# A change to a kernel

A Trainium2 kernel in raw Bass. Each change is traced through the code before it is run; then its result is given, and at the end why.

## The inputs

From the reference program:

~~~python
D_MODEL = 1024
BATCH = 1
SEQ = 256
DEPTH = 1
CTX_LEN = 256
GRID_W = 64
MIX_W = D_MODEL
F_W = MIX_W // 2
F_GROUPS = 4
F_GROUP_W = F_W // F_GROUPS
DN_W = MIX_W - F_W
DN_HEADS = 4
DK = DN_W // DN_HEADS
DV = DN_W // DN_HEADS
QK_W = DN_HEADS * DK
V_W = DN_HEADS * DV
CONV_CH = 2 * QK_W + V_W
W_IN = F_W + CONV_CH + V_W + 4 * DN_HEADS
CONV_K = 3
CHUNK = 64
N_GROUPS = 4
EXPERTS_PER_GROUP = 8
N_EXPERTS = N_GROUPS * EXPERTS_PER_GROUP
TOP_K = 2
D_EXPERT = D_MODEL // 2
MOE_BLOCK = 128
EPS = 1e-6
DEPTH_2 = 2
N_MEM = 256
ROPE_THETA = 500000.0
Q_BLOCK = 128
MLA_HEADS = 8
MLA_NOPE = 64
MLA_ROPE = 32
MLA_V = 64
MLA_Q_LORA = 384
MLA_KV_LORA = 256
SGU_GROUPS = 4
SGU_GROUP_DIM = 64
SGU_WIDTH = SGU_GROUPS * SGU_GROUP_DIM
SGU_CHUNK = 128
DIFF_HEADS = 4
DIFF_QK_DIM = 32
DIFF_V_DIM = 2 * DIFF_QK_DIM
DIFF_ROT = (2 * DIFF_QK_DIM) // 4 // 2
MIX_WIDTH = MLA_HEADS * MLA_V + SGU_WIDTH + DIFF_HEADS * DIFF_V_DIM
P_CQ = MLA_Q_LORA
P_CKV = MLA_KV_LORA
P_KR = MLA_ROPE
def setup_inputs(seed=0):
    out = dict(first_inputs(seed))
    for name, value in second_inputs(seed + 1).items():
        if name != "x":
            out[name + "_2"] = value
    return out
def setup_inputs(seed=0):
    import zlib
    import numpy as np
    out = dict(_drawn_inputs(seed))
    spreads = {}
    factors = {'c_ctx': 3.241,
     'b_mod': 3.002,
     'norm1_g': 4.751,
     'onorm_g': 5.153,
     'norm2_g': 4.104,
     'b_group': 34.559,
     'b_router': 6.402,
     'mla_cq_g_2': 8.0,
     'mla_ckv_g_2': 4.325,
     'diff_lam_k1_2': 3.22,
     'diff_lam_k2_2': 3.563,
     'ffn_conv_b_2': 5.746,
     'sgu_norm_g_2': 3.955,
     'sgu_b_s_2': 4.087,
     'diff_sub_g_2': 3.681}
    for name, (base, spread) in spreads.items():
        noise = np.random.default_rng([zlib.crc32(name.encode()), seed]).standard_normal(out[name].shape)
        drawn = base * np.exp(spread * noise) if base else spread * noise
        out[name] = jnp.asarray(drawn.astype(out[name].dtype))
    for name, factor in factors.items():
        out[name] = (out[name] * factor).astype(out[name].dtype)
    return out
~~~

## The kernel

This version passes the check below. Parts that the changes do not touch are left out, as marked.

~~~python
from contextlib import ExitStack
import concourse.bass as bass
from concourse import mybir
F32 = mybir.dt.float32
I32 = mybir.dt.int32
ALU = mybir.AluOpType
ACT = mybir.ActivationFunctionType
AX = mybir.AxisListType
P = 128
D = 1024
T = 256
TT = T // P
KC = D // P
EPS = 1e-6
H1 = 4
NEXP, NGRP, EPG = 32, 4, 8
DFF = 2816
GRID_R, GRID_W = 4, 64
PW = GRID_W + 2
SLOT = 2048
SLOTS = 12
NEG = -1.0e30
BLK = 32
MLA_H, MLA_D, MLA_R = 8, 96, 32
DIFF_H = 4
XH = 4
N_FREQ = 24
LAYERS = 2
SLOTN = 64
TSLOT = SLOTN // TT
PAIRS = NEXP // 2
FFN_PAIRS = DFF // 256
LATE = 9
UP_SUMS = 2 * (FFN_PAIRS - 1)
W_SUMS, SUMS_AT = UP_SUMS + 15 + FFN_PAIRS, {"win": 0, "mix": 5, "q": 8, "mem": 11, "ffn": 14}
W_JOINS, JOINS_AT = UP_SUMS + 14, {"win": 0, "mix": 4, "q": 6, "mem": 8, "ffn": 10, "down": 10 + UP_SUMS}
Y_SUMS, Y_AT = 18, {"win": 0, "mix": 4, "q": 8, "mem": 10, "ffn": 14}
QUADS = PAIRS // 2
XSLOTS = 3
# ... lines 40 to 45 stand in the diff
BASE = 4
N_FIRST = 9 * KC + 16 * KC + 9 * 12
S_MOE = S_EXP * NEXP
S_KV = QUADS
S_LAYER = 8 + 2 + 1 + 4 + 4 + 4 + 3 * FFN_PAIRS
S_LATE = S_PRE + S_MOE + S_KV
S_ALL = S_LATE + 8 + LAYERS * S_LAYER
def offsets(sizes):
    at, out = 0, {}
    for name, n in sizes:
        out[name] = (at, n)
        at += n
    return out, at
PAR_1 = [("c", 2 * KC), ("bmod", 6 * KC), ("norm1", KC), ("wgates", KC * 16), ("conv", 9 * 12),
         ("norm2", KC), ("final", KC), ("onorm", 1), ("wroute", KC * 36)]
PAR_L = [("mix_pre", KC), ("mix_post", KC), ("cq", 3), ("ckv", 2), ("mem_pre", KC), ("mem_post", KC),
         ("mem_kv", KC), ("ffn_pre", KC), ("ffn_post", KC), ("fconv", 3 * 44), ("fbias", 44), ("sgu_b", 4)]
PAR, N_PAR = offsets(PAR_1 + [(f"{n}{l}", k) for l in range(LAYERS) for n, k in PAR_L])
ROW_1 = [("alog", 8), ("dtb", 8), ("bgroup", 4), ("brouter", 32)]
ROW_L = [("sgu_g", 256), ("sub_g", 64), ("lam", 128)]
ROW, N_ROW = offsets(ROW_1 + [(f"{n}{l}", k) for l in range(LAYERS) for n, k in ROW_L])
CST, N_CST = offsets([("ident", P), ("ones", P), ("selg", 16), ("invf", N_FREQ), ("cum0", P), ("cum1", P),
                      ("dftc", 2 * P), ("first4", 4), ("first8", 8), ("iota", TSLOT)])
def constants():
    import numpy as np
    c = np.zeros((P, N_CST), np.float32)
    def put(name, a):
        o, n = CST[name]
        c[:, o:o + n] = np.asarray(a, np.float64).reshape(P, n)
    i, j = np.arange(P)[None, :], np.arange(P)[:, None]
    put("ident", i == j)
    put("ones", np.ones((P, P)))
    put("cum0", j <= i)
    put("cum1", j >= i)
    put("selg", j % 32 == np.arange(16)[None, :])
    t = np.arange(T)
    ang = 2 * np.pi * ((t[:, None] * t[None, :]) % T) / T
    s = 1.0 / np.sqrt(T * P)
    dft = np.concatenate([np.cos(ang) * s, np.sin(ang) * s], 1).reshape(TT, P, 2 * T).transpose(1, 0, 2)
    t = np.arange(P)
# ... lines 86 to 94 left out
def trunk_kernel(nc, stream, par_d, row_d, cst_d, dft_d, xc_d, mem_d, pos_d, sguw_d, out_d):
    ctx = ExitStack()
    with ctx:
# ... lines 98 to 111 left out
        ps = ctx.enter_context(nc.psum_tensor("ps", [P, 8, 512], F32))
        def view(t, at, *dims):
# ... lines 114 to 119 left out
            elif len(dims) == 3:
# ... lines 121 to 131 left out
        ident, ones = C("ident"), C("ones")
# ... lines 133 to 141 left out
        def bank(b, *dims):
            n = 1
            for d in dims:
                n *= d
            k = -(-n // 512)
            v = ps[:, b:b + k, :].rearrange("p a b -> p (a b)")[:, 0:n]
            if len(dims) == 2:
                v = v.rearrange("p (a b) -> p a b", a=dims[0])
            elif len(dims) == 3:
                v = v.rearrange("p (a b c) -> p a b c", a=dims[0], b=dims[1])
            return v
        def over(a, shape, axis=1):
            return a.unsqueeze(axis).to_broadcast(shape)
        def wA(s, c, half, kc=KC):
            n = SLOT // kc
            return ring[:, s % SLOTS, c * n + half * P:c * n + half * P + P]
        def wB(s, c, lo, n, kc=KC, width=None):
            w = width or SLOT // kc
            return ring[:, s % SLOTS, c * w + lo:c * w + lo + n]
        mods = S(6 * KC, 2)
        mulxc = S(KC, 2)
        mul2 = S(KC)
        beta = S(2, 4, H1)
        gt = S(2, 4, H1)
        gc = S(2, 4, H1)
        eg = S(2, 4, H1)
        ed = S(2, 4, H1)
        et = S(2, 4, H1)
        ngc, neg_eg, bed = S(2, 4, H1), S(2, 4, H1), S(2, 4, H1)
        rk, rq, rqe = S(4, H1), S(TT, H1), S(2, TT, H1)
        osum = S(TT, H1)
        cvec, rst = S(36), S(TT)
        gtmp, gtmp2 = S(4, 8), S(4, 8)
        nega = S(8)
        posf = S(TT)
        ang, angk, cosx, sinx = S(TT, N_FREQ), S(TT, N_FREQ), S(TT, N_FREQ), S(TT, N_FREQ)
        logits = S(TT, 36)
        r4a, r4b, r8a, r8b, r8c = S(TT, 4), S(TT, 4), S(TT, 8), S(TT, 8), S(TT, 8)
        elp = S(TT, 32)
        r1v = S(7, TT)
        comb, routed, rank_next = S(TT, 32), S(TT, 32), S(TT, 36)
        rank = rank_next[:, :, 0:32]
        load, rounds_f = S(32), S(4)
        graw = S(4, 16)
# ... lines 186 to 191 stand in the diff
        ctxT = A(0, KC, T)
        gate_w = [par[:, PAR["wgates"][0] + 16 * c:PAR["wgates"][0] + 16 * c + 32] for c in range(KC)]
        grow = A(18080, 2 * T)
        krow = A(0, 2 * T)
        hA = A(2048, KC, 2 * T)
        sqA = A(12960, KC, 2 * T)
        rsA = A(17056, 2 * T)
        silu_c = A(19104, KC, 32)
        modrow_a, modrow_b = [[A(at + T * k, T) for k in range(2)] for at in (17568, 7168)]
        padx = A(6144, 12, (GRID_R + 2) * PW)
        padc = A(10896, 8, T + 2)
        vT = A(0, H1, 2 * T)
        qT = A(12960, H1, T)
        kT = A(13984, H1, 2 * T)
        zT = A(16032, H1, T)
        ft = A(17056, TT, 512)
        catF, oT = A(18080, H1, T), A(17056, H1, T)
        sqq = A(6144, H1, T)
        dftG = A(7728, 2, 2 * T)
        bR, bS = A(7728, 2, H1, P), A(9312, 2, H1, P)
        bV2, bV = A(0, 2, H1, P), A(1024, 2, H1, P)
        vtok = A(10896, 4, H1, P)
        ktok = A(19456, 4, H1, P)
        sqo, otok = A(0, TT, H1, P), A(1024, TT, H1, P)
        scr = ring[:, BASE:SLOTS, :].rearrange("p a b -> p (a b)")
        def X_(at, *dims):
            return view(scr, at, *dims)
        dftT = X_(0, TT, 2 * T)
        bX = X_(1024, 32, P)
        gQ = X_(5120, 4, H1, P)
        bB, tT = X_(7168, 16, 64), X_(8192, 32, BLK)
        qE = X_(7168, 4, H1, P)
        sqk = X_(9216, H1, 2 * T)
        bY, bZ, nN = X_(9216, BLK, BLK), X_(10240, BLK, BLK), X_(9216, 32, BLK)
        flatZ = X_(10240, BLK * BLK)
        h64 = X_(9216, 2, 16, 64)
        qtok, qetok = X_(9216, TT, H1, P), X_(10240, 4, H1, P)
        tmp_s, hS = X_(11264, 256), X_(11264, 32, BLK)
        bF = X_(12288, 32, P)
# ... lines 231 to 242 left out
        rs = A(4096, 2 * T)
        h2tok = A(12160, TT, D)
# ... lines 245 to 249 left out
        ytok = A(10112, TT, D)
# ... lines 251 to 259 left out
        km0, vm0 = view(extra, 0, KC, T), view(extra, 2048, TT, D)
# ... lines 261 to 279 left out
        vm = view(ring[:, (BASE + LATE + 2) % SLOTS, :], 0, TT, D)
# ... lines 281 to 298 left out
        v_step, a_step = sem("v_step"), sem("a_step")
# ... lines 300 to 317 left out
        o_ps, o_sq, osum_ok, o_ok = [
            sem("o_" + n) for n in ("ps", "sq", "sum", "ok")]
# ... lines 320 to 331 left out
        xq_ok, xs_ps, xr_ok, xc_ok, hc_ok = [sem("norm_" + n) for n in ("sq", "sum", "root", "x", "h")]
# ... lines 333 to 375 left out
        def up_done(l, n):
            return (UP_SUMS + 1) * l + n + 2 + l // (LAYERS - 1)
# ... lines 378 to 452 left out
        def late_jobs():
            at, n = {}, KV_START
            for l in range(LAYERS):
# ... lines 456 to 460 left out
                n += 4 + (2 * sum(KV_GAP) if l == 0 else 0)
# ... lines 462 to 464 left out
        def _(pool):
            nc.gpsimd.memset(arena[:, 6144:12960], 0.0).then_inc(fill_ok, 1)
            def tt(out, a, b, op=ALU.mult):
                return nc.gpsimd.tensor_tensor(out, a, b, op)
# ... lines 469 to 514 left out
            def ffn(l):
                def third(n):
# ... lines 517 to 520 left out
                    elif 3 <= n < UP_SUMS + 3:
                        pool.wait_ge(up_ps, up_done(l, n - 3))
                    elif n >= UP_SUMS + 3:
# ... lines 524 to 542 left out
        def new_step(eng, step):
            n = [0]
            def mark(ins):
                n[0] += 1
                ins.then_inc(step, 1)
                return n[0]
            def reached(k):
                eng.wait_ge(step, k)
            def link(ins):
                reached(mark(ins))
            return link, mark, reached
# ... lines 554 to 563 left out
        def _(pe):
# ... lines 565 to 568 left out
            def mm(out, lhsT, rhs, start=True, stop=True, inc=None, tr=False, skip=False):
                if tr:
                    i = nc.tensor.transpose(out, lhsT, rhs)
                else:
                    i = nc.tensor.matmul(out, lhsT, rhs, start=start, stop=stop, skip_group_check=skip)
                if inc is not None:
                    i.then_inc(inc, 1)
                elif pend[0]:
                    i.then_inc(free2 if late[0] else free, pend[0])
                    pend[0] = 0
                return i
# ... lines 580 to 639 left out
            def idle_products(b, n):
                for _ in range(n):
                    mm(bank(b, P), ones, ident)
# ... lines 643 to 653 left out
            idle_products(2, 10)
            for i in range(4):
# ... lines 656 to 659 left out
                idle_products(2, 3)
# ... lines 661 to 700 left out
            def turns(b, src, sig):
                for hd in range(H1):
                    mm(bank(b, H1, P)[:, hd, :], src(hd), ident, tr=True, inc=sig if hd == H1 - 1 else None)
            def rows(c):
# ... lines 705 to 707 left out
                heads(3 + c % 2, lambda hd: gt[:, d, (s, s ^ 1)[d], hd:hd + 1].to_broadcast([P, P]),
# ... lines 709 to 738 left out
            idle_products(2, 4)
            pe.wait_ge(first_a, 3)
            for t in range(4):
                mm(bank(5, 16)[:, 4 * t:4 * t + 4], krow[:, tok(t)], ident[:, 0:P:32], inc=l2_ps if t == 3 else None)
# ... lines 743 to 807 left out
            idle_products(6, 12)
# ... lines 809 to 867 left out
            idle_products(2, 8)
# ... lines 869 to 963 left out
            for i, t in enumerate((1, 0)):
                pe.wait_ge(tok_ok, 6 + i + 1)
                for hd in range(H1):
                    mm(bank((2, 4)[t], H1, P)[:, hd, :], otok[:, t, hd, :], ident, tr=True,
# ... lines 968 to 974 left out
            def stats(c):
# ... lines 976 to 992 left out
                for t in range(TT):
                    mm(bank(3 + 2 * t, KC, P)[:, c, :], xm[:, c, t * P:t * P + P], ident, tr=True,
                       inc=tok_ps if c == KC - 1 else None)
            for k in range(S_OUT):
                s = arrive()
                for half in range(2):
# ... lines 999 to 1004 left out
                    elif k or half:
# ... lines 1006 to 1010 left out
            idle_products(2, 8)
# ... lines 1012 to 1038 left out
            def quad(r, i, i0, first=False):
                def quads(k, c):
                    return r * (QUADS * k) + i * k + (i0 * k + c)
                for q in range(2):
                    def at(k, c):
                        return r * (PAIRS * k) + i * (2 * k) + ((2 * i0 + q) * k + c)
                    def arrive_moe(j):
# ... lines 1046 to 1048 left out
                        elif first and q == 0:
# ... lines 1050 to 1054 left out
                    def turn_hidden():
                        pe.wait_ge(hid_ok, at(1, 1))
                        for k in range(4):
                            mm(bank(2, 4, P)[:, k, :], hid[:, k * P:k * P + P], ident, tr=True,
# ... lines 1059 to 1080 left out
                    if q == 0:
# ... lines 1082 to 1092 left out
                        for t in range(TT):
                            mm(bank(1, T)[:, t * P:t * P + P], selw[:, t].rearrange("p e n -> p (e n)"), ident, tr=True,
# ... lines 1095 to 1116 left out
                mm(bank(1, 1), ident, ident[:, 0:1])
# ... lines 1118 to 1129 left out
            mm(bank(0, 1), ident, ident[:, 0:1], inc=moe_ps)
# ... lines 1131 to 1170 left out
            def sums(k):
                for c in (0, 1, 6, 7) if k in PAIRED else range(KC):
# ... lines 1173 to 1176 left out
                    mm(bank(3, T), ones, sq[:, c, :], c == 0, c == KC - 1, xs_ps if c == KC - 1 else None)
# ... lines 1178 to 1180 left out
                    for c in range(4):
                        one, two = (mov, wt) if flip else (wt, mov)
                        mm(products(b)[:, r, :], one[:, c, :], two[:, c, :], c == 0, c == 3, inc if c == 3 else None)
                product(0, a11, src[:, 0:4, 0:P])
                product(1, a12, src[:, 4:8, 0:P])
                pe.wait_ge(wsum_ok, ready)
                product(4, a22, hsum[:, 3])
                product(5, wsum[:, 0], hsum[:, 0])
                product(2, wsum[:, 1], hsum[:, 1])
                if third is not None:
                    pe.wait_ge(third_ok, third)
                product(6, wsum[:, 2], hsum[:, 2])
                product(3, wsum[:, 3], src[:, 4:8, P:T], done)
            def out_proj(k, src, chunk_ready):
                l, o = (k - 2) // 6, (k - 2) % 6 // 2
                assert pos[0] == out_slot(l, o)
                for n in range(4):
                    s = arrive()
                    if n in (1, 2):
                        seven((5, 2)[n - 1], s, src, hs, ws[n - 1], sums_at(l, ("mix", "mem")[o], n + 1), y_sum)
                        release()
                        continue
                    for half in range(2):
                        for c in range(KC):
                            if n == 0 and half == 0:
                                chunk_ready(c)
                            mm(bank(4 + n, 2, T)[:, half, :], wA(s, c, half), src[:, c, :], c == 0, c == KC - 1,
                               y_sum if half and c == KC - 1 else None)
                    release()
            def token_squares(k):
                for c in (0, 1, 6, 7):
                    if c < 2:
                        pe.wait_ge(xp_ok, PAIRED.index(k) + 1)
                    else:
                        pe.wait_ge(xq_ok, 8 * k + c + 1)
                    for t in range(TT):
                        mm(bank(3, TT)[:, t:t + 1], sq[:, c, t * P:t * P + P], ones[:, 0:1], c == 0 and t == 0, False,
                           skip=True, inc=xs_ps if c == KC - 1 and t else None)
            def gap(k, fill, second=True):
# ... lines 1220 to 1225 stand in the diff
                    sums(k + 1)
                if fill:
                    mem_kv(KV_GAP[2])
            mem_kv(1)
            sums(0)
            mem_kv(1)
            sums(1)
            mem_kv(KV_START - 2)
            for l in range(LAYERS):
                n0 = 1 + 6 * l
                h0 = 24 * l
                q0 = LATE_JOBS[f"q{l}"]
                assert pos[0] == win_slot(l)
                for k in range(3):
                    s = arrive()
                    if k == 1:
                        seven(4, s, h, hs2, ws[0], sums_at(l, "win", 2), y_sum)
                        release()
                        continue
                    for half in range(2 if k < 2 else 1):
                        late_a(s, half, h, h0 if k == 0 and half == 0 else None)
                    if k == 2:
                        late_b(s, h, range(TT), P, 32)
                    release()
                for k in range(5):
                    s = arrive()
                    if k < 3:
                        if k:
                            pe.wait_ge(cb_ok, joins_at(l, "win", k))
                        seven((6, 4, 6)[k], s, h, hs2, ws[(1, 0, 1)[k]], sums_at(l, "win", 3 + k), y_sum, True)
                    else:
                        late_b(s, h, range(TT), 0, T)
                    release()
                    if k == 0:
                        pe.wait_ge(cq_ok, l + 1)
                        for lo, hi in ((0, 3), (3, 5)):
                            for c in range(lo, hi):
                                mm(bank(3, 2, T)[:, lo // 3, :], ones, sq[:, c, :], c == lo, c == hi - 1,
                                   cs_ps if c == 4 else None)
# ... lines 1265 to 1269 left out
                def turn(k):
# ... lines 1271 to 1273 left out
                    if k < 2:
                        for c in range(2):
                            for t in range(TT):
                                mm(bank(b, 2, T)[:, c, t * P:t * P + P],
                                   dt_[:, t, k * 256 + c * P:k * 256 + c * P + P], ident, tr=True,
                                   inc=tq_ps if c and t else None)
                    else:
                        src = qt if k < 6 else kc
                        for hh in range(2):
                            hd = 2 * ((k - 2) % 4) + hh
                            for t in range(TT):
                                mm(bank(b, 2, T)[0:MLA_D, hh, t * P:t * P + P],
                                   src[:, t, hd * MLA_D:hd * MLA_D + MLA_D], ident, tr=True,
                                   inc=tq_ps if hh and t else None)
                def scores(u):
# ... lines 1289 to 1297 left out
                    elif u < 12:
# ... lines 1299 to 1312 left out
                def turn_p(u):
# ... lines 1314 to 1316 left out
                    if u == 0:
                        idle_products(3, 7)
                    pe.wait_ge(p_ok, g + 1)
                    for kt in range(TT):
                        for t in range(TT):
                            mm(bank(3, TT, T)[:, kt, t * P:t * P + P], Pb[q][:, t, kt * P:kt * P + P], ident,
# ... lines 1323 to 1345 left out
                def turn_out(k):
                    pe.wait_ge(ot_ok, 2 * l + k + 1)
                    b = late_bank()
                    for c in range(2):
                        for t in range(TT):
                            mm(bank(b, 2, T)[:, c, t * P:t * P + P], (ob, ot)[k][:, t, c * P:c * P + P], ident, tr=True,
# ... lines 1352 to 1410 left out
                    if c == 0:
                        pe.wait_ge(o2_ev, 12 * l + 8)
                        pe.wait_ge(late_ev, ljobs[0])
                out_proj(n0 + 1, cat, heads_ready)
                mem_kv(1, within=lambda: sums(n0 + 1))
                mem_kv(KV_MIX - 1)
                assert ljobs[0] == q0
                for k in range(4):
                    s = arrive()
                    if k in (1, 2):
                        if k == 1:
                            token_squares(n0 + 2)
                        if k == 2:
                            pe.wait_ge(late_ev, ljobs[0])
                        seven((6, 0)[k - 1], s, h, hs2, wq[k - 1], sums_at(l, "q", k + 1), y_sum)
                    else:
                        if k:
                            pe.wait_ge(cb_ok, joins_at(l, "q", 2))
                        for half in range(2):
                            late_a(s, half, h, h0 + 8 if k == 0 and half == 0 else None)
                    release()
                    if k:
                        scores(11 + k)
                    if k > 1:
                        turn_p(10 + k)
                    if k > 2:
                        values(9 + k)
                scores(15)
                turn_p(14)
                values(13)
                turn_p(15)
                values(14)
                values(15)
                def mem_ready(c):
                    if c % 2 == 0:
                        pe.wait_ge(o2_ev, 12 * l + 9 + c // 2)
                out_proj(n0 + 3, cat2, mem_ready)
                gap(n0 + 3, l == 0, l + 1 < LAYERS)
                def up_first():
# ... lines 1450 to 1456 stand in the diff
                            for c in range(KC):
                                last = c == KC - 1
                                if ahead and w + half == 0:
                                    pe.wait_ge(xq_ok, 8 * (n0 + 4) + c + 1)
                                elif half == 0 and w == int(ahead):
                                    pe.wait_ge(hc_ok, h0 + 16 + c + 1)
                                mm(bank(2 + w, 2, T)[:, half, :], wA(s, c, half), (xg if ahead and w == 0 else h)[:, c, :],
                                   c == 0, last, up_ps if last and half and (w or ahead) else None)
                                if ahead and w + half == 0:
                                    mm(bank(3, T), ones, sq[:, c, :], c == 0, last, xs_ps if last else None)
                        release()
                def up(i):
                    assert pos[0] == up_slot(l, i)
                    for w in range(2):
                        s = arrive()
                        n = joins_at(l, "ffn", 2 * (i - 1) + w)
                        if i > 1:
                            pe.wait_ge(cb_ok, n - 1)
                        elif w:
                            pe.wait_ge(conv2_ok, FFN_PAIRS * l + 1)
                        at = 2 * (i - 1) + w
                        seven(2 * w, s, h, hs, wf[at % 3], sums_at(l, "ffn", at + 2), up_ps, third=third_at(l, at))
                        release()
                def down(steps):
                    slots = [arrive() for _ in steps]
                    for i, s in zip(steps, slots):
                        assert BASE + (ffn_slot(l, UP_SUMS + i)) % LATE == s
                    tail = len(steps) > 1
                    order = (2, 3, 0, 1) if steps[0] == 0 else range(4)
                    def product(i, s, r, p):
                        at = UP_SUMS + i
                        a11, a12, a21, a22 = down_blocks(ring[:, s % SLOTS, :])
                        f, fs, w = f_all[i], f_sums[i % 3], wf[at % 3]
                        wt, mov = {0: (a11, f[:, 0, 0:P]), 1: (a12, f[:, 1, 0:P]), 2: (w[:, 1], fs[:, 1]),
                                   3: (w[:, 3], f[:, 1, P:T]), 4: (a22, fs[:, 3]), 5: (w[:, 0], fs[:, 0]),
                                   6: (w[:, 2], fs[:, 2])}[r]
                        last = r == 3 and (tail or p == order[3])
                        mm(products(2 * p)[:, r, :], wt[:, p, :], mov, i == 0 and r in (0, 4), False, skip=True,
                           inc=None if not last else dn_ps if not tail else y_sum if i == steps[-1] else None)
                    def sums_ready(i):
# ... lines 1497 to 1516 left out
                gap(n0 + 5, l == 0, l + 1 < LAYERS)
        @block.scalar
        def _(act):
# ... lines 1520 to 1546 left out
            def root(dst, src, n):
                return A_(dst, src, ACT.Sqrt, scale=1.0 / n, bias=EPS)
            def norm_root(dst=rs[:, 0:T]):
                act.wait_ge(ss_ps, norms[0])
                root(dst, bank(4, T), D).then_inc(root_ok, 1)
# ... lines 1552 to 1574 left out
            for i in range(S_MOD_A):
                mod_rows(i)
                if i == 1:
                    act.wait_ge(ss_ps, 1)
                    root(rsA, bank(4, 2 * T), D).then_inc(root_ok, 1)
                elif i == 4:
                    lift(range(4))
                elif i == 6:
                    lift((4, 5))
                elif i == 7:
# ... lines 1585 to 1662 left out
            root(rk.rearrange("p t h -> p (t h)"), bank(5, 16), 1).then_inc(root_ok, 1)
# ... lines 1664 to 1698 left out
            root(rq.rearrange("p t h -> p (t h)"), bank(5, 8), 1).then_inc(root_ok, 1)
# ... lines 1700 to 1774 left out
            root(osum, osum, P).then_inc(root_ok, 1)
            act.wait_ge(moe_ps, 1)
            root(rs[:, T:2 * T], bank(3, T), D).then_inc(root_ok, 1)
# ... lines 1778 to 1781 left out
            root(rst, bank(7, TT), D).then_inc(root_ok, 1)
            act.wait_ge(gate_v, 4)
            for t in range(TT):
                act.wait_ge(tok_ps, t + 1)
                A_(h2tok[:, t, :], bank(3 + 2 * t, D), ACT.Copy, scale=rst[:, t:t + 1]).then_inc(norm_ok, 1)
# ... lines 1787 to 1789 left out
            act.wait_ge(rounds_ok, 1)
            rounds = act.value_load(rounds_i[0:1, 0:1], min_val=1, max_val=T // SLOTN)
            def quad(r, i):
                def quads(k, c):
                    return r * (QUADS * k) + i * k + c
                for q in range(2):
                    def at(k, c):
                        return r * (PAIRS * k) + i * (2 * k) + (q * k + c)
                    if q == 0:
                        act.wait_ge(kv_ps, quads(2, 1))
                        A_(km0[:, bass.ds(i, 1), :], bank(0, 1, T), ACT.Copy).then_inc(kv_ev, 1)
                    act.wait_ge(gu_ps, at(1, 1))
                    A_(sg, bank(2, 512), ACT.Silu).then_inc(sg_ok, 1)
                    if q == 0:
                        act.wait_ge(kv_ps, quads(2, 2))
                        A_(vm0[:, :, bass.ds(i * P, P)], bank(1, TT, P), ACT.Copy).then_inc(kv_ev, 1)
                    act.wait_ge(tr_ps, at(1, 1))
                    A_(hidT, bank(2, 4, P), ACT.Copy).then_inc(hidT_ok, 1)
            with act.Fori(0, rounds) as r:
                with act.Fori(0, QUADS) as i:
                    quad(r, i)
            ljobs, kvn = [0], [0]
            def late_take():
                act.wait_ge(late_ps, ljobs[0] + 1)
                ljobs[0] += 1
                return (ljobs[0] - 1) % 2
            def late_out(dst, src, fn=ACT.Copy):
                A_(dst, src, fn).then_inc(late_ev, 1)
            def evac_kv(n):
                for _ in range(n):
                    j = kvn[0]
                    kvn[0] += 1
                    b = late_take()
                    late_out(km[:, j, :] if j < 8 else vm[:, j % 2, (j // 2 - 4) * T:(j // 2 - 3) * T], bank(b, T))
            def x_squares(x_at, g=None, cs=range(KC), to=None):
                for c in cs:
                    act.wait_ge(xc_ok, x_at + c + 1)
                    if to is not None:
                        nc.scalar.mul(to[:, c, :], xT[:, c, :], g[:, c:c + 1]).then_inc(hc_ok, 1)
                    elif g is not None:
# ... lines 1830 to 1837 stand in the diff
                    for p in range(4):
                        act.wait_ge(cb_ok, joins_at(m // 3, "down", p + 1))
                        A_(sq[:, 2 * p:2 * p + 2, :], ffn_out.rearrange("p (h q) t -> p q h t", h=2)[:, p], ACT.Square)\
                            .then_inc(xq_ok, 2)
                        for c in (p, p + 4):
                            i = nc.scalar.mul(y[:, c, :], ffn_out[:, c, :], g[:, c:c + 1])
                        i.then_inc(yg_ok, 1)
                    return
                for n in range(4):
                    joined = n in (1, 2)
                    out = cb[:, 0, 2 * n - 2:2 * n, :] if joined else bank(4 + n, 2, T)
                    if joined:
                        act.wait_ge(cb_ok, joins_at(m // 3, ("mix", "mem")[m % 3], n))
                    else:
                        act.wait_ge(y_sum, y_at(m // 3, ("mix", "mem")[m % 3], n + 1))
                    A_(sq[:, 2 * n:2 * n + 2, :], out, ACT.Square).then_inc(xq_ok, 2)
                    for c in (2 * n, 2 * n + 1):
                        i = nc.scalar.mul(y[:, c, :], out[:, c % 2, :], g[:, c:c + 1])
                    i.then_inc(yg_ok, 1)
            def gap(k, x_at, fill, ahead=None):
                x_root(k)
                if fill:
                    evac_kv(KV_GAP[0])
                x_squares(x_at, ahead, range(5))
                if fill:
                    evac_kv(1)
                x_squares(x_at, ahead, range(5, KC))
                if fill:
                    evac_kv(KV_GAP[1] - 1)
                x_root(k + 1)
                if fill:
                    evac_kv(KV_GAP[2])
            x_squares(0)
            evac_kv(1)
            x_root(0)
            evac_kv(1)
            x_squares(8)
            x_root(1)
            evac_kv(KV_START - 2)
            for l in range(LAYERS):
# ... lines 1878 to 1890 left out
                root(rs[:, 0:T], bank(3, T), 384)
                root(rs[:, T:2 * T], bank(3, 2 * T)[:, T:2 * T], 256).then_inc(sm_ok, 1)
# ... lines 1893 to 1895 left out
                root(st8b, st8b, 64).then_inc(sm_ok, 1)
# ... lines 1897 to 1919 left out
                def outs(u):
# ... lines 1921 to 1924 left out
                    elif u < 12:
# ... lines 1926 to 1962 left out
                root(st8, st8, 64).then_inc(sm_ok, 1)
# ... lines 1964 to 1984 left out
                act.wait_ge(xs_ps, n0 + 3)
                root(rt, bank(3, TT), D).then_inc(xr_ok, 1)
# ... lines 1987 to 2000 left out
                gap(n0 + 3, x0 + 8, l == 0, None if l + 1 < LAYERS else PR(f"ffn_pre{l}"))
                for i in range(FFN_PAIRS):
                    f = FFN_PAIRS * l + i
                    q = i % 2
                    if i == 0:
                        act.wait_ge(up_ps, (UP_SUMS + 1) * l + 1 + l // (LAYERS - 1))
                        if l + 1 == LAYERS:
                            act.wait_ge(hc_ok, 24 * LAYERS + 1)
                    elif i > 1:
# ... lines 2010 to 2020 left out
                if l + 1 < LAYERS:
# ... lines 2022 to 2024 left out
            for n in range(2):
                act.wait_ge(xc_ok, 16 + 24 * LAYERS - 4 + 4 * n)
# ... lines 2027 to 2029 left out
        def _(dve):
            V = nc.vector
            link, mark, reached = new_step(dve, v_step)
            signal = new_signal(dve)
            MUL, ADD, SUB, MAX = ALU.mult, ALU.add, ALU.subtract, ALU.max
            def tt(out, a, b, op=MUL):
                return V.tensor_tensor(out, a, b, op)
# ... lines 2037 to 2041 left out
            def rstd(v):
                roots[0] += 1
                dve.wait_ge(root_ok, roots[0])
                link(V.reciprocal(v, v))
# ... lines 2046 to 2069 left out
            def mod_add(lo, n, banks):
                dve.wait_ge(modt_ps, lo + n)
                for k in range(2):
                    at = slice(2 * lo, 2 * (lo + n))
                    dst = mods[:, at, :].rearrange("p (m r k) v -> p m r k v", r=2, k=2)[:, :, k]
                    tt(dst, bank(banks[k], 512)[:, T:T + 2 * n].rearrange("p (m k v) -> p m k v", k=2, v=2),
                       PR("bmod")[:, at].rearrange("p (m r k) -> p m r k", r=2, k=2)[:, :, k].unsqueeze(3)
                       .to_broadcast([P, n // 2, 2, 2]), ADD).then_inc(mods_ok, 1)
            for m in range(S_MOD_A // 2):
                at = slice(2 * m, 2 * m + 2)
                dve.wait_ge(modt_ps, 2 * m + 2)
                for k, o in enumerate((0, KC)):
                    tt(mods[:, o + 2 * m:o + 2 * m + 2, :],
                       bank(turn_bank[m], 8)[:, 4 * k:4 * k + 4].rearrange("p (k v) -> p k v", v=2),
                       PR("bmod")[:, o + 2 * m:o + 2 * m + 2].unsqueeze(2).to_broadcast([P, 2, 2]), ADD).then_inc(mods_ok, 1)
                dve.wait_ge(mods_ok, 2 * m + 2)
                link(stt(mulxc[:, at, :], mods[:, KC + 2 * m:KC + 2 * m + 2, :], 1.0,
                         PR("norm1")[:, at].unsqueeze(2).to_broadcast([P, 2, 2]), ADD, MUL))
# ... lines 2088 to 2091 left out
            for l in range(LAYERS):
# ... lines 2093 to 2122 left out
            def log_decays():
                dve.wait_ge(rope_a, 2)
                for l in range(LAYERS):
# ... lines 2126 to 2131 left out
                signal(tt(gt.rearrange("p d t h -> p t d h"), gtmp.rearrange("p t (d h) -> p t d h", d=2),
                          nega.rearrange("p (d h) -> p d h", d=2).unsqueeze(1).to_broadcast([P, 4, 2, H1])), gate_v)
# ... lines 2134 to 2174 left out
            for j in range(BLK - 1):
                m = BLK - 1 - j
                t_ = view(tmp_s, 0, m, j + 1)
                link(tt(t_, bY[:, j + 1:, j].unsqueeze(2).to_broadcast([P, m, j + 1]),
                        bZ[:, j, 0:j + 1].unsqueeze(1).to_broadcast([P, m, j + 1])))
# ... lines 2180 to 2281 left out
            for c in range(KC):
# ... lines 2283 to 2291 left out
                elif c == 1:
                    rstd(rs[:, T:2 * T])
                elif c in (2, 3):
                    at = slice(4 * c - 8, 4 * c - 4)
                    i = tt(memN[:, at, :], memN[:, at, :], over(rs[:, T:2 * T], [P, 4, T]))
                    if c == 3:
                        i.then_inc(mem_ok, 1)
                elif c == 4:
                    V.memset(ytok[:, :, 0:512], 0.0).then_inc(ylow_ok, 1)
                    V.memset(ytok[:, :, 512:D], 0.0).then_inc(yhigh_ok, 1)
# ... lines 2302 to 2311 left out
            signal(V.reciprocal(rst, rst), gate_v)
# ... lines 2313 to 2326 left out
            link(tt(elp.rearrange("p t (g e) -> p t g e", g=4), le.rearrange("p t (g e) -> p t g e", g=4),
                    r4b.unsqueeze(3).to_broadcast([P, TT, 4, 8])))
# ... lines 2329 to 2342 left out
            def quad(v, at):
                return v[:, :, at].unsqueeze(3).to_broadcast([P, TT, 4, TSLOT])
            iota = C("iota").unsqueeze(1).unsqueeze(1).to_broadcast([P, TT, 4, TSLOT])
# ... lines 2346 to 2363 left out
            link(V.reciprocal(w1, w1))
# ... lines 2365 to 2369 left out
                link(tt(comb[:, t, :].rearrange("p (g e) -> p g e", g=4), over(r4b[:, t, :], [P, 4, 8], 2),
                        over(r8b[:, t, :], [P, 4, 8])))
            rounds = dve.value_load(rounds_i[0:1, 0:1], min_val=1, max_val=T // SLOTN)
            link(ts(rank_next[:, :, 32:36], rank[:, :, 0:4], -float(TSLOT), ADD))
            with dve.Fori(0, rounds) as r:
                with dve.Fori(0, PAIRS // 2) as i:
                    def quads(k, c):
                        return r * (PAIRS // 2 * k) + i * k + c
                    for q in range(2):
                        def at(k, c):
                            return r * (PAIRS * k) + i * (2 * k) + (q * k + c)
                        if q == 0:
                            dve.wait_ge(sel_ok, quads(1, 1))
                            tt(selw, sel, quad(comb, bass.ds(i * 4, 4))).then_inc(swt_ok, 1)
                            dve.wait_ge(swt_ok, quads(1, 1))
                            dve.wait_ge(g_ps, quads(4, 4))
                            tt(sel, iota, quad(rank_next, bass.ds(i * 4 + 4, 4)), ALU.is_equal).then_inc(sel_ok, 1)
                        dve.wait_ge(sg_ok, at(1, 1))
                        tt(hid, sg, bank(3, 512)).then_inc(hid_ok, 1)
                        if q == 0:
                            dve.wait_ge(selw_ps, quads(1, 1))
                            V.tensor_copy(selT, bank(1, TT, P)).then_inc(selT_ok, 1)
                        else:
                            for k in range(4):
                                dve.wait_ge(g_ps, quads(4, 5 + k))
                                shifted(k)
                        for o in range(2):
                            dve.wait_ge(y_ps, at(2, 1 + o))
                            for e in range(2):
                                for t in range(TT):
                                    lo, to = e * SLOTN + t * TSLOT, (2 * q + e) * TSLOT
                                    ins = V.tensor_copy(ytok[to:to + TSLOT, t, 512 * o:512 * o + 512],
                                                        bank(2 + o, 512)[lo:lo + TSLOT, :])
                            ins.then_inc((ylow_ok, yhigh_ok)[o], 1)
                ts(rank_next, rank_next, -float(TSLOT), ADD).then_inc(rank_dn, 1)
                dve.wait_ge(rank_dn, r + 1)
            small_roots = [0]
            def small_rstd(v):
                small_roots[0] += 1
# ... lines 2409 to 2426 stand in the diff
            dve.wait_ge(moe_ps, 2)
            for c in range(KC):
                stt(xT[:, c, :], bank(4 + c // 2, 2, T)[:, c % 2, :], mods[:, 5 * KC + c, 0:1], xT[:, c, :])\
                    .then_inc(xc_ok, 1)
            scaled(xT, 0, PR("final"), xc_ok)
            for l in range(LAYERS):
                n0 = 1 + 6 * l
                g0 = 16 * l
                e0 = LATE_JOBS[f"in{l}"]
                def token_sums(v, to=hs):
                    b11, b21, b12, b22 = v[:, 0:4, 0:P], v[:, 4:8, 0:P], v[:, 0:4, P:T], v[:, 4:8, P:T]
                    link(tt(to[:, 0], b12, b11, SUB))
                    tt(to[:, 2], b22, b12, SUB)
                    link(tt(to[:, 1], b22, to[:, 0], SUB))
                    tt(to[:, 3], b21, to[:, 1], SUB).then_inc(wsum_ok, 1)
                def weight_sums(n, to):
                    dve.wait_ge(full2[n % LATE], 16 * (n // LATE + 1))
                    a11, a12, a21, a22 = blocks(ring[:, (BASE + n % LATE) % SLOTS, :])
                    link(tt(to[:, 0], a21, a22, ADD))
                    tt(to[:, 2], a11, a21, SUB)
                    link(tt(to[:, 1], to[:, 0], a11, SUB))
                    tt(to[:, 3], a12, to[:, 1], SUB).then_inc(wsum_ok, 1)
                def halves(v):
                    return v.rearrange("p (a t) -> p a t", a=2)
                def join(b, low, high, w):
                    m = products(b)
                    two = [P, 2, P]
                    u = halves(ub[:, w])
                    link(V.tensor_copy(first_p[:, w], m[:, 0, :]))
                    link(tt(low, over(first_p[:, w], two), m[:, 1:3, :], ADD))
                    link(tt(u, over(low[:, 1], two), m[:, 5:7, :], ADD))
                    tt(low[:, 1], u[:, 0], m[:, 3, :], ADD)
                    tt(high, over(u[:, 1], two), m[:, 4:6, :], ADD).then_inc(cb_ok, 1)
                def join_in(n):
                    dve.wait_ge(y_sum, y_at(l, "win", n + 1))
                    if n == 0:
                        join(4, halves(cv[:, 2, :]), halves(cv[:, 3, :]), 0)
                    else:
                        at = (n - 1) * T
# ... lines 2466 to 2477 left out
                small_rstd(rs)
                for c in range(5):
                    g = PR(f"cq{l}")[:, c:c + 1] if c < 3 else PR(f"ckv{l}")[:, c - 3:c - 2]
                    i = stt(cv[:, c, :], cv[:, c, :], g, rs[:, 0:T] if c < 3 else rs[:, T:2 * T], MUL, MUL)
# ... lines 2482 to 2490 left out
                def table(v, lo, n, k):
                    return v[:, :, lo:lo + n].unsqueeze(2).to_broadcast([P, TT, k, n])
# ... lines 2493 to 2498 left out
                link(rotate(krt[:, :, 0:16], krt[:, :, 16:32], cosx[:, :, 0:16], sinx[:, :, 0:16],
                            kv[:, :, :, 64:80], kv[:, :, :, 80:96], tk,
                            lambda v: v.unsqueeze(2).to_broadcast([P, TT, 8, 16])))
# ... lines 2502 to 2513 left out
                link(tt(vv, vv, st.unsqueeze(3).to_broadcast(s8), SUB))
# ... lines 2515 to 2517 left out
                link(tt(vv, vv, stb.unsqueeze(3).to_broadcast(s8)))
# ... lines 2519 to 2545 left out
                def normalize(u):
# ... lines 2547 to 2549 left out
                    link(V.reciprocal(rinv[:, q, 0:n], rsum[:, q, 0:n]))
# ... lines 2551 to 2577 left out
                for u in range(4, 12):
# ... lines 2579 to 2581 left out
                    if u == 5:
                        small_rstd(st8)
                        link(ts(st8, st8, 1.0 - (0.8 - 0.6 * 2.718281828459045 ** (-0.3 * l)), MUL))
                        link(tt(otv, otv, st.unsqueeze(3).to_broadcast(s8)))
# ... lines 2586 to 2603 left out
                dve.wait_ge(xr_ok, n0 + 3)
                link(V.reciprocal(rt, rt))
                ts(rts, rt, 256 ** -0.5, MUL)
                link(ts(nrt, rt, -256 ** -0.5, MUL))
# ... lines 2608 to 2644 left out
                if l + 1 == LAYERS:
                    dve.wait_ge(up_ps, (UP_SUMS + 1) * l + 1)
                    tt(bank(2, 2, T), bank(2, 2, T), over(rs[:, 0:T], [P, 2, T])).then_inc(hc_ok, 1)
# ... lines 2648 to 2683 left out
def kernel(**inputs):
# ... lines 2685 to 2705 left out
    put(tiles(np.stack([first[:, :D].reshape(D, QUADS, P), first[:, D:].reshape(D, QUADS, P)], 2).reshape(D, 2 * D), 256))
    kv = tiles(kv, 256)
    put(kv[0:2])
    for l in range(LAYERS):
        w = a["w_in_2"][l]
        wp = np.zeros((D, 2048), np.float32)
# ... lines 2712 to 2724 left out
        down = down.reshape(FFN_PAIRS, 2, P, D).transpose(0, 2, 1, 3).reshape(FFN_PAIRS, P, 2 * D)
# ... lines 2726 to 2756 left out
    for l in range(LAYERS):
# ... lines 2758 to 2782 left out
    return np.ascontiguousarray(y.transpose(1, 0, 2).reshape(D, T).T).reshape(1, T, D)
~~~

## The check

Each version is built for the chip and then run in the instruction-level simulator with its race detector on. The run must end, and the outputs must be finite and agree with the reference within bounds. A version can fail by a data race, a semaphore race, a deadlock, NaN or inf, wrong values, a read of memory that it has not written, or a refusal by the build. The simulator fills memory that was never written with NaN and refuses most reads of bytes that still belong to an earlier tile.

## Change 1, to the kernel above

~~~diff
--- before.py
+++ after.py
@@ -40,6 +40,7 @@
 KV_START, KV_MIX, KV_GAP = 4, 2, (1, 2, 1)
 S_MOD_A, S_MOD_B, S_IN, S_OUT = 8, 16, 10, 4
 S_EXP = 6
+SHORT = [6 * LAYERS - 2, 6 * LAYERS]
 PAIRED = [k for k in range(2, 1 + 6 * LAYERS) if k % 2 == 0 or k < 6 * LAYERS - 2]
 C_FIRST = 2 * P + 16 + N_FREQ
 S_PRE = S_MOD_A + S_IN + S_MOD_B + S_OUT
@@ -186,6 +187,8 @@
         mx, nmx, rsum, rinv = S(2, 4), S(2, 4), S(2, 4), S(2, 4)
         lam_p, lam_s, nlam = S(2, 32), S(4), S(2)
         st8, st8b = S(8), S(8)
+        def norm_at(k):
+            return k + 1 + sum(1 for n in SHORT if n < k)
         rt, rts, nrt = S(TT), S(TT), S(TT)
         def A(at, *dims):
             return view(arena, at, *dims)
@@ -1220,6 +1223,12 @@
                 if fill:
                     mem_kv(KV_GAP[0], within=lambda: sums(k))
                     mem_kv(KV_GAP[1])
+                elif k in SHORT:
+                    token_squares(k)
+                    pe.wait_ge(xr_ok, norm_at(k) + 1)
+                    for t in range(TT):
+                        mm(bank(1, T)[:, t * P:t * P + P], rt[:, t:t + 1].to_broadcast([P, P]), ident,
+                           inc=xs_ps if t else None)
                 else:
                     sums(k)
                 if second:
@@ -1450,7 +1459,7 @@
                     ahead = l + 1 == LAYERS
                     pe.wait_ge(late_ev, ljobs[0])
                     if ahead:
-                        idle_products(1, 12)
+                        idle_products(0, 12)
                     for w in range(2):
                         s = arrive()
                         for half in range(2):
@@ -1830,8 +1839,11 @@
                         nc.scalar.mul(xg[:, c, :], xT[:, c, :], g[:, c:c + 1])
                     A_(sq[:, c, :], xT[:, c, :], ACT.Square).then_inc(xq_ok, 1)
             def x_root(k):
-                act.wait_ge(xs_ps, k + 1)
-                root(rs[:, 0:T], bank(3, T), D).then_inc(xr_ok, 1)
+                act.wait_ge(xs_ps, norm_at(k))
+                if k in SHORT:
+                    root(rt, bank(3, TT), D).then_inc(xr_ok, 1)
+                else:
+                    root(rs[:, 0:T], bank(3, T), D).then_inc(xr_ok, 1)
             def y_squares(m, y, g):
                 A_(warm, C("ones")[:, 0:1], ACT.Sqrt)
                 if m % 3 == 2:
@@ -2409,18 +2421,25 @@
                 dve.wait_ge(sm_ok, small_roots[0])
                 link(V.reciprocal(v, v))
             def x_rstd(k):
-                dve.wait_ge(xr_ok, k + 1)
+                dve.wait_ge(xr_ok, norm_at(k))
                 link(V.reciprocal(rs[:, 0:T], rs[:, 0:T]))
             def scaled(dst, k, g, done):
                 x_rstd(k)
                 for c in range(KC):
                     stt(dst[:, c, :], xT[:, c, :], g[:, c:c + 1], rs[:, 0:T], MUL, MUL).then_inc(done, 1)
             def add_scaled(y, k, m):
-                x_rstd(k)
+                factor = rs[:, 0:T]
+                if k in SHORT:
+                    factor = bank(1, T)
+                    dve.wait_ge(xr_ok, norm_at(k))
+                    V.reciprocal(rt, rt).then_inc(xr_ok, 1)
+                    dve.wait_ge(xs_ps, norm_at(k) + 1)
+                else:
+                    x_rstd(k)
                 dve.wait_ge(yg_ok, 4 * m + 4)
-                n = mark(tt(y[:, 0, :], y[:, 0, :], rs[:, 0:T]))
+                n = mark(tt(y[:, 0, :], y[:, 0, :], factor))
                 for c in range(KC):
-                    n1 = mark(tt(y[:, c + 1, :], y[:, c + 1, :], rs[:, 0:T])) if c + 1 < KC else None
+                    n1 = mark(tt(y[:, c + 1, :], y[:, c + 1, :], factor)) if c + 1 < KC else None
                     reached(n)
                     tt(xT[:, c, :], xT[:, c, :], y[:, c, :], ADD).then_inc(xc_ok, 1)
                     n = n1
~~~

### Trace

1. Hunks in order.
- `SHORT = [6 * LAYERS - 2, 6 * LAYERS]` is [10, 12].
- `norm_at(k)` is a count for `xs_ps` and `xr_ok`.
- PE `gap` gains a branch: `token_squares(k)` in bank 3, a wait on `xr_ok`, and two products of broadcast `rt` into bank 1.
- `up_first` moves its idle products from bank 1 to bank 0.
- ACT `x_root` writes `rt` for SHORT norms.
- DVE `x_rstd` uses the new count. `add_scaled` inverts `rt`, increments `xr_ok`, and multiplies `y` by `bank(1, T)`.

2. Which norms take the branch? `gap(n0 + 3, l == 0, ...)` and `gap(n0 + 5, ...)` give k=4, 6 for l=0 with `fill` true, and k=10, 12 for l=1 with `fill` false. Both SHORT entries reach the `elif`. `second` is false there, so no `sums(11)` follows; norm 11 is formed inside `up_first`.

3. Values of `norm_at`: 0→1, 9→10, 10→11, 11→13, 12→14. The untouched waits `act.wait_ge(xs_ps, n0 + 3)` and `dve.wait_ge(xr_ok, n0 + 3)` are 4 and 10 for norms 3 and 9. No SHORT norm precedes these, so they agree.

4. PE's `xs_ps`. Norms 0 to 9 leave 10. `token_squares(10)` increments once, at c=7, t=1, giving 11. The broadcast pair increments at t=1, giving 12. `up_first` with `ahead` increments at c=7, giving 13. `token_squares(12)` gives 14, and its broadcast 15. ACT waits for 11, 13, 14; DVE waits for 12 and 15. All match.

5. `xr_ok` now has two incrementers. ACT's root 10 gives 11, DVE waits 11 and its reciprocal gives 12, and PE waits 12. ACT's root 11 waits `xs_ps` 13, which PE issues only after passing `xr_ok` 12, so the increment to 13 cannot come before DVE's. Then root 12 gives 14, DVE gives 15, PE waits 15. Can DVE's wait for 13 be met by another increment? No: the sequence is one chain across engines. The semaphore question closes.

6. Is there a cycle? PE waits for DVE's reciprocal. DVE waits only for ACT's root before it; `yg_ok` is waited for afterwards. The root waits for token sums already issued by PE. ACT issues its y squares before `x_root`, as those squares feed the sums. No cycle appears in the printed lines.

7. `token_squares` for 10 and 12. `PAIRED` is 2..9, 10, 12, so `.index(k)` exists. Both helpers walk chunks 0, 1, 6, 7 for paired norms. The waits are `xp_ok` for c<2 and `xq_ok` up to 8k+8. At k=12, `y_squares` increments `xq_ok` by 2 on each of four p, so 8k+8 is reached. The first product has `start` and clears the bank's bits; column 1 then finds its bit clear and overwrites, as the Trainium skill's PSUM page says for a group without `first_mm`. Later chunks accumulate in both columns.

8. Bank 3 before the token sums. At k=10 `seven(2, ...)` filled banks 2 and 3. The first token product waits for `xp_ok`, the paired squares, which need chunks 2 to 5 and hence the join of n=2. At k=12 `products(2)` holds banks 2 and 3; chunks 2 and 3 likewise need join p=1. Pool's pairing lines are left out, but the four remaining chunks imply it. After the sums, ACT's root reads bank 3. The next PE writer there is `mm(bank(3, T), ones, ...)` in `up_first`, after PE passed `xr_ok` 12, hence after root 10.

9. The value. Product t gives out[m, n] = sum over p of rt[p,t]·ident[p,n] = rt[n,t], on every row m. Columns t·128+n are the token order that `rs[:, 0:T]` had. The root uses scale 1/D and EPS, and the reciprocal precedes the broadcast. A broadcast stationary operand already appears with `gt[...].to_broadcast([P, P])`. The second start clears bits, not the t=0 data.

10. Is bank 1 free at k=10? `seven(0, ...)` in the q projection covered banks 0 and 1, and PE waits `cb_ok` for q join 2 before k=3. The k=3 `late_a` job uses a late bank, and the `late_ev` wait in `up_first` comes after the broadcast. Does anything earlier cover it? That job's query feeds the last memory attention units, and `mem_ready` waits `o2_ev` to 12·l+12 for their outputs, so the evacuation lies upstream. The score and value bank choices are left out; `o2_ev` covers their ends too.

11. Bank 1 at k=12. `products(0)` spans banks 0 and 1, seven blocks of 128. Its join, p=0, precedes `cb_ok` for p+1=1, then ACT's squares, then `xq_ok`, which PE waits for to the last chunk. The broadcast therefore follows the DVE reads.

12. Who overwrites bank 1 while DVE reads it? In `up_first`, idle products now use bank 0, weights use `bank(2)` and `bank(3)`. The old `idle_products(1, 12)` would have collided; it moved. Next is `up(1)` with `seven(0, ...)`, banks 0 and 1. Before it PE waited for `hc_ok` in w=1, raised by DVE's scaling after the last `add_scaled` read; ACT's root 11 also needs the finished squares of xT. After k=12 no printed PE write follows.

13. Bank 0 for the idle products: late jobs are closed by `late_ev` just before, q join 2 by `cb_ok`, and attention by `o2_ev`. Its next use is `seven(0)`, on PE itself.

14. `rt` hazards. DVE's reads for norm 9 (`rts`, `nrt`) finish before memory attention, upstream of root 10. PE's stationary reads for k=10 end at `xs_ps` 12, and root 12 waits for 14. `rs` is left unwritten by norm 10 and is read next only after root 11.

15. Operand rules: DVE's multiply takes one PSUM input, `factor`, plus SBUF `y`, fp32; the PSUM page allows one. `rt` is in SBUF, and no Pool access to bank 1 is added. The reciprocal-to-PE dependency is carried by its own increment.

16. Weighing: counts, values and bank lifetimes close. The riskiest new access is DVE's long read of bank 1 beside PE's running ahead into the FFN; the move to `idle_products(0, 12)` and the `hc_ok` wait close it. The remaining doubt is in unprinted attention banks. The forecast is a pass.

Verdict before the run: it passes the check (chance of passing: 84 in 100).

### Result

The version passed the check. It also gave the right result on a Trainium2 chip.

## Why change 1 passed

A near version failed with a data race:

~~~text
PsumBankConflict: PSUM bank conflict (core 0): DVE READ(ps) and the earlier PE WRITE(ps) both use PSUM bank 1, partitions 0-31, and nothing orders them: the earlier instruction is PE instruction #5452 and engine DVE is only synchronized with PE instructions through #5442.
Prior Instruction I-6376 :  PE Matmult out=[dt.float32@ps_set+512:[[4096, 128], [1, 128]]] in=[dt.float32@cst_set:[[852, 128], [1, 128]], dt.float32@cst_set+128:[[852, 128], [1, 128]]] start_tensor_calc=True stop_tensor_calc=True tile_size=(128, 128) tile_position=(0, 0) 
[cut]
~~~

From that version to this one:

~~~diff
--- before.py
+++ after.py
@@ -1460,5 +1460,5 @@
                     pe.wait_ge(late_ev, ljobs[0])
                     if ahead:
-                        idle_products(1, 12)
+                        idle_products(0, 12)
                     for w in range(2):
                         s = arrive()
~~~

The weakest place is bank 1 after norm 10. In `add_scaled`, `factor = bank(1, T)` is read by eight multiplies on DVE, while PE has already gone on to `up_first`. DVE waits for `xs_ps` at `norm_at(k) + 1`, which is 12 and covers PE only through the broadcast product. Nothing after that product on PE waits for DVE's reads before the idle products begin.

`idle_products(0, 12)` keeps it right, because the products write bank 0. Bank 0 was drained by `cb_ok` for q join 2 and by `pe.wait_ge(late_ev, ljobs[0])`. PE next writes bank 1 in `up(1)`, after `hc_ok` waits whose increments DVE makes once its reads are over.

The near version had `idle_products(1, 12)`. Its message names a PE Matmult to `ps_set+512`, which is bank 1, with both operands in `cst_set`, the second at `+128`. That is the form of `mm(bank(b, P), ones, ident)`. It is instruction #5452, and DVE is ordered with PE only through #5442.

The rule is in the message: two engines must not use one bank and the same partitions unordered. The Trainium skill's PSUM page agrees and says the chip raises `PSUM_COLLISION` when such accesses coincide. The near version on a chip is not run.

The trace in hindsight. The forecast was right. Step 12 decided it: it placed DVE's reads of bank 1 beside PE's run into `up_first`, said the old `idle_products(1, 12)` would have collided, and gave the `hc_ok` wait before `seven(0, ...)`. The near version's message confirms that collision. Step 13 gave the reason bank 0 is free.

The counts hold on recount: `norm_at` gives 11, 13 and 14 for norms 10, 11 and 12, and DVE waits for `xs_ps` at 12 and 15.

Steps 8 and 10 leaned on left-out lines, for Pool's pairing and the attention banks, and step 6 on the order of ACT's y squares. The pass settles these doubts for the simulator; the correct chip result agrees.

To carry over. When a broadcast factor moves from SBUF into a PSUM bank that another engine reads over several instructions, check every later PE write to that bank, filler products included, for a wait that follows the last read.
